# A change to a kernel

A Trainium2 kernel in Tile. Each change is traced through the code before it is run; then its result is given, and at the end why.

## The reference

~~~python
import numpy as np
def setup_inputs():
    batch, dim = 1024, 4096
    return {
        "x": np.random.randn(batch, dim).astype(np.float32),
        "y": np.random.randn(batch, dim).astype(np.float32),
    }
def reference(x: np.ndarray, y: np.ndarray) -> np.ndarray:
    z = x * y
    return (0.5 * z * (1 + np.tanh(np.sqrt(2 / np.pi) * (z + 0.044715 * z ** 3)))).astype(np.float32)
import numpy as _np_drawn
_drawn = setup_inputs
def setup_inputs():
    _np_drawn.random.seed(50398192)
    return _drawn()
~~~

## The kernel

This version passes the check below.

~~~python
from contextlib import ExitStack
import concourse.bass as bass
import concourse.tile as tile
from concourse import bass_utils, mybir
from concourse._compat import with_exitstack
F32 = mybir.dt.float32
GELU = mybir.ActivationFunctionType.Gelu_apprx_tanh
X_LOADS = [(0, 16384), (16384, 32768)]
Y_LOADS = [(0, 16384, 0), (16384, 24576, 0), (24576, 32768, 8192)]
STEP = 4096
STORES = [(0, 16384), (16384, 32768)]
Y_RING = 16384
def _hoist(nc, issued):
    here = nc.cur_bb.bb.instructions
    first = nc.main_func.blocks[0].instructions
    for ins in issued:
        del here[next(k for k, i in enumerate(here) if i is ins or i.name == ins.name)]
    engine = issued[0].engine
    at = next(
        k
        for k, i in enumerate(first)
        if i.engine == engine and type(i).__name__ == "InstDrain"
    )
    first[at:at] = issued
@with_exitstack
def kernel_body(
    ctx: ExitStack,
    tc: tile.TileContext,
    x: bass.AP,
    y: bass.AP,
    out: bass.AP,
):
    nc = tc.nc
    P = nc.NUM_PARTITIONS
    x_r = x.flatten_outer_dims().rearrange("(p a) c -> p (a c)", p=P)
    y_r = y.flatten_outer_dims().rearrange("(p a) c -> p (a c)", p=P)
    out_r = out.flatten_outer_dims().rearrange("(p a) c -> p (a c)", p=P)
    total_f = x_r.shape[1]
    tc.close()
    tc.compile()
    xs = nc.alloc_sbuf_tensor("xs", [P, total_f], F32).ap()
    ys = nc.alloc_sbuf_tensor("ys", [P, Y_RING], F32).ap()
    sem_x = [nc.alloc_semaphore(f"sem_x{i}") for i in range(len(X_LOADS))]
    sem_y = [nc.alloc_semaphore(f"sem_y{i}") for i in range(len(Y_LOADS))]
    sem_o = [nc.alloc_semaphore(f"sem_o{i}") for i in range(len(STORES))]
    sem_w = nc.alloc_semaphore("sem_w")
    sem_mul = nc.alloc_semaphore("sem_mul")
    sem_act = nc.alloc_semaphore("sem_act")
    def load_x(i):
        a, b = X_LOADS[i]
        return nc.sync.dma_start(out=xs[:, a:b], in_=x_r[:, a:b]).then_inc(sem_x[i], 16)
    def load_y(i):
        a, b, r = Y_LOADS[i]
        return nc.sync.dma_start(
            out=ys[:, r : r + b - a], in_=y_r[:, a:b]
        ).then_inc(sem_y[i], 16)
    scratch = nc.dram_tensor("first_write", [16, 128], F32, kind="Internal").ap()
    first = nc.scalar.dma_start(out=scratch[:, :], in_=x_r[:16, :128])
    first.then_inc(sem_w, 16)
    _hoist(nc, [first.ins])
    _hoist(nc, [load_x(0).ins, load_y(0).ins])
    load_x(1)
    for i in (1, 2):
        nc.sync.wait_ge(sem_mul, (Y_LOADS[i][1] - Y_LOADS[1][0]) // STEP)
        load_y(i)
    n = 0
    for i, (a, b, r) in enumerate(Y_LOADS):
        for j, (xa, xb) in enumerate(X_LOADS):
            if xa <= a < xb:
                nc.vector.wait_ge(sem_x[j], 16)
        nc.vector.wait_ge(sem_y[i], 16)
        for c in range(a, b, STEP):
            nc.vector.tensor_mul(
                out=xs[:, c : c + STEP],
                in0=xs[:, c : c + STEP],
                in1=ys[:, r + c - a : r + c - a + STEP],
            ).then_inc(sem_mul, 1)
            n += 1
            nc.scalar.wait_ge(sem_mul, n)
            nc.scalar.activation(
                out=xs[:, c : c + STEP], in_=xs[:, c : c + STEP], func=GELU
            ).then_inc(sem_act, 1)
    for i, (a, b) in enumerate(STORES):
        nc.sync.wait_ge(sem_act, b // STEP)
        nc.sync.dma_start(out=out_r[:, a:b], in_=xs[:, a:b]).then_inc(sem_o[i], 16)
    for i in range(len(STORES)):
        nc.sync.wait_ge(sem_o[i], 16)
    nc.sync.wait_ge(sem_w, 16)
    nums = sorted(s.num for s in [*sem_x, *sem_y, *sem_o, sem_w, sem_mul, sem_act])
    assert nums == list(range(nums[0], nums[-1] + 1))
    nc.sync.sem_clear(range(nums[0], nums[-1] + 1))
_INS = ['x', 'y']
_OUTS = [((1024, 4096), 'float32')]
def kernel(**inputs):
    import numpy as _np
    import concourse.bacc as _bacc
    import concourse.tile as _tile
    from concourse import mybir as _mybir
    from concourse.bass_utils import run_bass_kernel_spmd as _run
    nc = _bacc.Bacc("TRN2", target_bir_lowering=False, num_devices=1)
    arrays, args = {}, []
    for name in _INS:
        a = _np.ascontiguousarray(inputs[name])
        if a.dtype.kind in "iu":
            a = a.astype(_np.int64)
        arrays[f"in_{name}_dram"] = a
        args.append(nc.dram_tensor(f"in_{name}_dram", a.shape, _mybir.dt.from_np(a.dtype), kind="ExternalInput").ap())
    for i, (shape, dtype) in enumerate(_OUTS):
        dt = _mybir.dt.from_np(_np.dtype(dtype))
        args.append(nc.dram_tensor(f"out_{i}_dram", shape, dt, kind="ExternalOutput").ap())
    with _tile.TileContext(nc) as tc:
        kernel_body(tc, *args)
    r = _run(nc, [arrays], core_ids=[0])
    got = tuple(r.results[0][f"out_{i}_dram"] for i in range(len(_OUTS)))
    return got[0]
~~~

## The check

Each version is built for the chip and then run in the instruction-level simulator with its race detector on. The run must end, and the outputs must be finite and agree with the reference within bounds. A version can fail by a data race, a semaphore race, a deadlock, NaN or inf, wrong values, a read of memory that it has not written, or a refusal by the build. The simulator fills memory that was never written with NaN and refuses most reads of bytes that still belong to an earlier tile. Tile gives a tile its slot at its first write; tiles of one tag take their slots in the order in which the code first writes them, while other ready work may be reordered; a deadlock over slots is found when the kernel is built.

## Change 1, to the kernel above

~~~diff
--- before.py
+++ after.py
@@ -40,6 +40,7 @@
     tc.compile()
     xs = nc.alloc_sbuf_tensor("xs", [P, total_f], F32).ap()
     ys = nc.alloc_sbuf_tensor("ys", [P, Y_RING], F32).ap()
+    ws = nc.alloc_sbuf_tensor("ws", [P, 128], F32).ap()
     sem_x = [nc.alloc_semaphore(f"sem_x{i}") for i in range(len(X_LOADS))]
     sem_y = [nc.alloc_semaphore(f"sem_y{i}") for i in range(len(Y_LOADS))]
     sem_o = [nc.alloc_semaphore(f"sem_o{i}") for i in range(len(STORES))]
@@ -55,7 +56,7 @@
             out=ys[:, r : r + b - a], in_=y_r[:, a:b]
         ).then_inc(sem_y[i], 16)
     scratch = nc.dram_tensor("first_write", [16, 128], F32, kind="Internal").ap()
-    first = nc.scalar.dma_start(out=scratch[:, :], in_=x_r[:16, :128])
+    first = nc.scalar.dma_start(out=scratch[:, :], in_=ws[:16, :])
     first.then_inc(sem_w, 16)
     _hoist(nc, [first.ins])
     _hoist(nc, [load_x(0).ins, load_y(0).ins])
~~~

### Trace

1. The diff, hunk by hunk.
   - Hunk 1 adds `ws = nc.alloc_sbuf_tensor("ws", [P, 128], F32).ap()`, a new SBUF tensor of 128 partitions by 128 fp32, allocated after `xs` and `ys`.
   - Hunk 2 changes the source of the DMA `first` from `x_r[:16, :128]` (DRAM input) to `ws[:16, :]` (SBUF). The destination `scratch`, the queue `nc.scalar` and `sem_w` with increment 16 stay.

2. Space. `xs` takes 32768 × 4 = 131072 bytes per partition and `ys` takes 16384 × 4 = 65536, together 196608. `ws` adds 128 × 4 = 512, giving 197120 bytes. The Trainium skill's SBUF page puts about 208 KiB (212992 bytes) per partition in reach after the DMA scratch. About 15,700 bytes remain, so the tensor fits.

3. Shapes. `ws[:16, :]` is [16, 128] fp32 and `scratch[:, :]` is [16, 128] fp32. Both sides have the same dtype, so there is no cast, which matters because a cast needs the GpSimd queue. SBUF to DRAM from the scalar queue is an ordinary store. The partition comes from dim 0. The operand is legal.

4. Who writes `ws` before `first` reads it? The writers in the body are:
   - `load_x`, which writes `xs[:, a:b]`.
   - `load_y`, which writes `ys[:, r : r + b - a]`, with r + b − a equal to 16384, 8192 and 16384, so never past the 16384 elements of `ys`.
   - `tensor_mul` and `activation`, both with `out=xs[:, c : c + STEP]`, with c at most 28672 and an end at 32768.
   
   No memset, DMA or compute instruction names `ws` as its output, and none of these ranges leaves its own tensor.

5. Could an earlier instruction have filled those bytes under another name? `tc.close()` and `tc.compile()` run before the allocation, and no Tile pool or tile is made in the printed code. Before them the body only builds DRAM views. In addition, `_hoist(nc, [first.ins])` deletes the instruction from the current block and inserts it in the first block, ahead of the scalar engine's `InstDrain`. The read therefore happens near the start of the program, before the loads can matter. Whatever preamble the builder emits is not printed; nothing printed gives it a reason to touch these new 512 bytes.

6. Is the read real even though `scratch` is unused? The DMA moves 16 × 128 elements from SBUF bytes of partitions 0 to 15. Its completion is required by `nc.sync.wait_ge(sem_w, 16)`, so it is issued and executed. `scratch` is `kind="Internal"` and nothing reads it back, so its contents cannot reach `out`. On values alone, the output would be unaffected. The check, however, counts the read of never-written memory itself as a failure, and the simulator holds NaN in such bytes. The 16 × 128 values fetched are therefore NaN patterns, met when the DMA reads its source.

7. Does the new source change ordering? In the old form the DMA read a DRAM input that nothing writes. In the new form it reads `ws`, which also has no writer, so there is no pair of accesses to race. `scratch` has this one writer and no reader. `sem_w` has one increment of 16, and the wait for 16 precedes `nc.sync.sem_clear`, so that semaphore stays ordered.

8. The remaining semaphores, run by hand.
   - First trip: c = 0, after `sem_x[0]` and `sem_y[0]` reach 16; `sem_mul` becomes 1 and ACT waits for 1.
   - `load_y(1)` waits for (16384 − 16384) // 4096 = 0, and writes `ys` elements 0 to 8191. Formula check: `Y_LOADS[i][1] - Y_LOADS[1][0]` for i = 1 is 24576 − 16384 = 8192, so the wait is for 2, not 0. Multiplies 1 and 2 read elements 0 to 8191, so the wait covers them.
   - `load_y(2)` waits for (32768 − 16384) // 4096 = 4, which covers elements 8192 to 16383.
   - Last trip: c = 28672, n = 8. The stores wait for `sem_act` 4 and 8.
   
   The semaphore numbering assertion is untouched, because `ws` allocates no semaphore. No cycle arises here.

9. Weighing. Space, shape, queue and ordering hold. The certain fault on every schedule is the hoisted DMA that reads `ws[:16, :]` with no writer anywhere. It is met at the start of the run, ahead of any output. NaN as a label is the second possibility, since the bytes are NaN-filled and are copied to `scratch`, but the uninitialised read comes first. A pass would need the simulator to let a plain DMA copy NaN into unused DRAM without complaint. The forecast is a failure by a read of memory never written.

Verdict before the run: it reads memory that it has not written, or goes out of bounds (chance of passing: 8 in 100).

### Result

The version read memory that it had not written, or went out of bounds.

~~~text
RuntimeError: Attempt to read data for sbuf tensor ws (id: 8) accessed memory that's uninitialized
~~~

## Trying a fix

Steps 4 and 5 found this fault: `ws` in the message is the tensor without a writer, read by the hoisted `first`. A repair can fill it, make the scalar queue wait for the fill, and keep `first` behind that wait, which the hoist would overtake.

~~~diff
--- before.py
+++ after.py
@@ -46,4 +46,5 @@
     sem_o = [nc.alloc_semaphore(f"sem_o{i}") for i in range(len(STORES))]
     sem_w = nc.alloc_semaphore("sem_w")
+    sem_fill = nc.alloc_semaphore("sem_fill")
     sem_mul = nc.alloc_semaphore("sem_mul")
     sem_act = nc.alloc_semaphore("sem_act")
@@ -57,7 +58,8 @@
         ).then_inc(sem_y[i], 16)
     scratch = nc.dram_tensor("first_write", [16, 128], F32, kind="Internal").ap()
+    nc.gpsimd.memset(ws[:, :], 0.0).then_inc(sem_fill, 1)
+    nc.scalar.wait_ge(sem_fill, 1)
     first = nc.scalar.dma_start(out=scratch[:, :], in_=ws[:16, :])
     first.then_inc(sem_w, 16)
-    _hoist(nc, [first.ins])
     _hoist(nc, [load_x(0).ins, load_y(0).ins])
     load_x(1)
@@ -88,5 +90,7 @@
         nc.sync.wait_ge(sem_o[i], 16)
     nc.sync.wait_ge(sem_w, 16)
-    nums = sorted(s.num for s in [*sem_x, *sem_y, *sem_o, sem_w, sem_mul, sem_act])
+    nums = sorted(
+        s.num for s in [*sem_x, *sem_y, *sem_o, sem_w, sem_fill, sem_mul, sem_act]
+    )
     assert nums == list(range(nums[0], nums[-1] + 1))
     nc.sync.sem_clear(range(nums[0], nums[-1] + 1))
~~~

The memset writes all of `ws`, and `first` is issued only after `sem_fill` reaches 1, so its source is written and ordered. The new semaphore stands in the cleared range, and the wait on `sem_w` orders the clear after the scalar wait. `_hoist` still serves the two loads. The memset waits for nothing, so no cycle arises. The remaining risk is a second fault that the early stop hid. Chance of passing: 93 in 100.

The patched version passed the check.

The run confirms the fill with its wait and the enlarged cleared range; it was not run on a chip, and no hunk was tested alone. The patch cures the fault and keeps `ws` as the source. It gives up the early issue: `first` now stays in the body, behind the memset. Keeping it early would mean hoisting the memset and the scalar wait too. The memset fills 128 partitions where `first` reads 16. Its zeros reach only `scratch`, which nothing reads, so the fill satisfies the check and changes nothing in `out`.

## Why change 1 failed

The deciding rule, that a plain DMA's read of SBUF needs an earlier write, comes from the check and the message. Before the change the source was `x_r[:16, :128]`, a kernel input that holds data before the first instruction, so the hoist could put the DMA ahead of the body's other instructions on the scalar queue with nothing to wait for.

On a chip (not run) the old bytes would be copied to `scratch`, which nothing reads, so `out` would be unaffected: only the checker objects.

The trace in hindsight. The verdict before the run was right. Step 4 decided it by listing every writer, step 5 placed the hoisted read at the start, and step 6 kept it real through `nc.sync.wait_ge(sem_w, 16)`. The result settles step 9's doubt: a plain DMA copying unwritten SBUF into unused DRAM is refused. It also bears out steps 2 and 3, since the build accepted the new tensor and the source.

Step 8 is false at "waits for (16384 − 16384) // 4096 = 0". The true value is (24576 − 16384) // 4096 = 2, which the same step then gives. Step 5 left the builder's preamble open because its lines are not printed; the message shows that nothing had filled the bytes. The patched version leaves the waits of step 8 as they were, and its run ended without a race or a deadlock.

To carry over. When the source of a read moves from an input tensor to a newly allocated SBUF tensor, list each writer of that tensor and confirm that every byte read is written, and its write complete, before the read at the place where it is issued, after any hoist. An unused destination does not excuse the read in this check.
